# A change to a kernel

A Trainium2 kernel in raw Bass. Each change is traced through the code before it is run; then its result is given, and at the end why.

## The inputs

From the reference program:

~~~python
D_MODEL = 1024
BATCH = 1
SEQ = 512
DEPTH = 2
ATT_HEADS = 8
ATT_KV_GROUPS = 2
ATT_HPG = ATT_HEADS // ATT_KV_GROUPS
HEAD_DIM = 64
D_ATT = ATT_HEADS * HEAD_DIM
D_KV = ATT_KV_GROUPS * HEAD_DIM
N_BRANCH = 3
CMP_LEN = 32
CMP_STRIDE = 16
CMP_HIDDEN = 256
SLC_BLOCK = 64
SLC_TOPN = 16
WINDOW = 512
Q_BLOCK = 128
SEL_FORCE = 1.0e4
REL_BUCKETS = 32
REL_MAX_DIST = 128
GMLP_GROUPS = 4
GMLP_GROUP_DIM = 64
D_GMLP = GMLP_GROUPS * GMLP_GROUP_DIM
GMLP_CHUNK = 128
SSM_HEADS = 4
SSM_HEAD_DIM = 64
D_SSM = SSM_HEADS * SSM_HEAD_DIM
SSM_GROUPS = 2
SSM_STATE = 128
SSM_CONV = 4
SSM_CHUNK = 256
D_XBC = D_SSM + 2 * SSM_GROUPS * SSM_STATE
D_MIX = D_ATT + D_GMLP + D_SSM
D_ATT_IN = D_ATT + 6 * D_KV + ATT_HEADS * N_BRANCH
D_GMLP_IN = 2 * D_GMLP
D_SSM_IN = D_SSM + D_XBC + SSM_HEADS
D_IN = D_ATT_IN + D_GMLP_IN + D_SSM_IN
D_FF = 2816
N_SUB = 3
ALPHA = (2 * DEPTH) ** 0.25
BETA = (8 * DEPTH) ** -0.25
LN_EPS = 1e-5
_first_inputs = first_inputs
D_MIX_2 = D_MODEL
def setup_inputs(seed=0):
    out = dict(first_inputs(seed))
    for name, value in second_inputs(seed + 1).items():
        if name != "x":
            out[name + "_2"] = value
    return out
def setup_inputs(seed=0):
    import zlib
    import numpy as np
    out = dict(_drawn_inputs(seed))
    spreads = {}
    factors = {'dn_norm_g_2': 5.558, 'sc_norm_g_2': 3.063, 'norm2_g_2': 2.956, 'final_norm_g_2': 2.863}
    for name, (base, spread) in spreads.items():
        noise = np.random.default_rng([zlib.crc32(name.encode()), seed]).standard_normal(out[name].shape)
        drawn = base * np.exp(spread * noise) if base else spread * noise
        out[name] = __import__('jax').numpy.asarray(drawn.astype(out[name].dtype))
    for name, factor in factors.items():
        out[name] = (out[name] * factor).astype(out[name].dtype)
    return out
~~~

## The kernel

This version passes the check below. Parts that the changes do not touch are left out, as marked.

~~~python
import math
from collections import namedtuple
from contextlib import ExitStack, contextmanager
import numpy as np
import concourse.bass as bass
from concourse import mybir
F32 = mybir.dt.float32
F32R = mybir.dt.float32r
ALU = mybir.AluOpType
ACT = mybir.ActivationFunctionType
AX = mybir.AxisListType
P = 128
T = 512
# ... lines 14 to 18 left out
DEPTH = 2
ALPHA = (2 * DEPTH) ** 0.25
LN_EPS = 1e-5
RMS_EPS = 1e-6
HEADS, GROUPS, HD = 8, 2, 64
HPG = HEADS // GROUPS
KV = GROUPS * HD
N_BRANCH = 3
CMP_LEN, CMP_STRIDE, CMP_HID = 32, 16, 256
N_CMP = (T - CMP_LEN) // CMP_STRIDE + 1
BUCKETS, MAX_DIST = 32, 128
Q_OFF = 0
KC_OFF = HEADS * HD
VW_OFF = KC_OFF + 5 * KV
GATE_OFF = KC_OFF + 6 * KV
GMLP_OFF = GATE_OFF + HEADS * N_BRANCH
D_GMLP, GG, GGD = 256, 4, 64
Z_OFF = GMLP_OFF + 2 * D_GMLP
D_SSM, SH, SG, NSTATE, SCONV = 256, 4, 2, 128, 4
XBC_OFF = Z_OFF + D_SSM
D_XBC = D_SSM + 2 * SG * NSTATE
XT = D_XBC // P
DT_OFF = XBC_OFF + D_XBC
D_IN = DT_OFF + SH
MASKED = -1.0e30
FLOOR = -1.0e29
DH, DHD, DCONV = 4, 128, 4
DW = DH * DHD
SCW, SCCONV = 512, 3
SCT = SCW // P
W2_COLS = 4 * DW + 2 * DH + 3 * SCW
LEVELS = 7
def rel_bucket_onehot():
    dist = T - 1 - np.arange(T + P)
    n = np.maximum(dist, 0)
    exact = BUCKETS // 2
    nf = np.maximum(n, 1).astype(np.float32)
    large = exact + (np.log(nf / exact) / math.log(MAX_DIST / exact) * (BUCKETS - exact)).astype(np.int32)
    bucket = np.where(n < exact, n, np.minimum(large, BUCKETS - 1))
    out = np.zeros((BUCKETS + 1, T + P), np.float32)
    seen = dist >= 0
    out[bucket[seen], np.nonzero(seen)[0]] = 1
    out[BUCKETS, ~seen] = 1
    return np.roll(out, 1 - P, axis=1)
def triangle():
    return (np.arange(T + P * 3)[None, :] - P * 3 >= np.arange(P)[:, None]).astype(np.float32)
def level_masks():
    i = np.arange(P)
    out = np.zeros((P, LEVELS, P), np.float32)
    for n in range(LEVELS):
        m = 1 << n
        out[:, n, :] = ((i[:, None] // (2 * m) == i[None, :] // (2 * m))
                        & ((i // m) % 2 == 0)[:, None] & ((i // m) % 2 == 1)[None, :])
    return out
class Memory:
    pass
class Ahead:
    def __init__(self, nc, tag, load, slots=2):
        self.landed = [nc.alloc_semaphore(f"{tag}_ahead{s}") for s in range(slots)]
        self.load = lambda sp: load(sp, self.landed)
@contextmanager
def stage(nc, name, signals, ahead=None):
    names = signals.split()
    sems = [nc.alloc_semaphore(f"{name}_{s}") for s in names]
    with nc.Block(name) as block:
        yield block, namedtuple("Signals", names)(*sems)
    nc.clear_and_free_semaphores(sems + (ahead.landed if ahead else []))
    nc.all_engine_barrier()
def const(nc, value, name):
    return nc.inline_tensor(np.ascontiguousarray(value, np.float32), name=name).ap()
def tensors(nc, memory, prefix):
    return lambda name, *shape: memory.enter_context(nc.sbuf_tensor(prefix + name, [P, *shape], F32))
def rounded(nc, memory, prefix):
    return lambda name, *shape: memory.enter_context(nc.sbuf_tensor(prefix + name, [P, *shape], F32R))
def product(pe, out, stationary, moving, first, last):
    (sh, sl), (mh, ml) = stationary, moving
    pe.matmul(out, sh, mh, start=first, stop=False, skip_group_check=True)
    pe.matmul(out, sh, ml, start=False, stop=False, skip_group_check=True)
    return pe.matmul(out, sl, mh, start=False, stop=last, skip_group_check=True)
def low_part(dve, low, value, high):
    return dve.tensor_tensor(low, value, high.bitcast(F32), ALU.subtract)
def chain(engine, sem):
    done = [0]
    def link(instruction):
        done[0] += 1
        instruction.then_inc(sem, 1)
        engine.wait_ge(sem, done[0])
        return instruction
# ... lines 107 to 113 stand in the diff
        onehot, tape, relx, vectors = sb("onehot", T + P), sb("tape", T + P), sb("relx", HEADS), sb("vectors", DEPTH, P)
        ada, part = sb("ada_chunks", 4, DT, T), sb("ada_part", 2, T)
        xT, h, mod = sb("xT", DT, T), sb("h", 4, T), sb("mod", 2 * DT)
        ada_landed = [S.ada0, S.ada1, S.ada2, S.ada3]
        @block.sync
        def _(sp):
            with nc.allow_non_contiguous_dma(reason="one vector as columns"):
                sp.dma_start(M.ccol[:], I.c[0].rearrange("(k p) -> p k", p=P)).then_inc(S.c_landed, 16)
            sp.dma_start(M.ident[:], const(nc, np.eye(P), "c_ident")).then_inc(S.consts, 16)
            sp.dma_start(M.ones[:], const(nc, np.ones((P, P)), "c_ones")).then_inc(S.consts, 16)
            for i in range(TT):
                sp.dma_start(M.xr[:, i, :], I.x[0, i * P:(i + 1) * P, :]).then_inc(S.x_landed, 16)
            for l in range(DEPTH):
                sp.dma_start(vectors[0:72, l, :], I.ada_b[l].rearrange("(r n) -> r n", n=P)).then_inc(S.vectors_landed, 16)
                sp.dma_start(vectors[72:96, l, :], I.ln_g[l].rearrange("s (d n) -> (s d) n", n=P)).then_inc(S.vectors_landed, 16)
# ... lines 129 to 147 stand in the diff
                    pe.wait_ge(S.copied, d - 3)
# ... lines 149 to 154 stand in the diff
            pe.matmul(M.ps[0:HEADS, 4, :], relx[0:BUCKETS + 1, :], onehot[0:BUCKETS + 1, 0:T],
# ... lines 156 to 170 stand in the diff
            act.activation(M.ccol[:], M.ccol[:], ACT.Silu).then_inc(S.c_ready, 1)
            for d in range(DT):
                act.wait_ge(S.turned, d + 1)
                act.copy(xT[:, d, :], M.ps[:, d % 4, :]).then_inc(S.copied, 1)
            for d in range(DT):
                act.wait_ge(S.h_value, d + 1)
                act.copy(M.h_high[:, d, :], h[:, d % 4, :]).then_inc(S.h_high, 1)
        @block.vector
        def _(dve):
            dve.memset(relx[BUCKETS:BUCKETS + 1, :], MASKED).then_inc(S.mask_row, 1)
            dve.wait_ge(S.c_ready, 1)
            link = chain(dve, S.mod_chain)
            def ada_chunk(n):
                dve.wait_ge(ada_landed[n], 16)
                if n >= 2:
# ... lines 186 to 191 stand in the diff
                                             ).then_inc(S.ada_mac if k < DT - 1 else S.ada_partial, 1)
            def columns(n):
                c = order[n]
                dve.wait_ge(S.ada_column, n + 1)
                cols = mod[:, 4 * c:4 * c + 4]
                link(dve.tensor_tensor(cols, M.ps[:, 7, 4 * c:4 * c + 4], M.columns[:, 0, 4 * c:4 * c + 4], ALU.add))
                if c >= 2:
                    link(dve.tensor_scalar(cols, cols, 1.0, None, ALU.add))
            def value(d):
                if d >= 4:
                    dve.wait_ge(S.h_ready, d - 3)
                dve.wait_ge(S.copied, d + 1)
                dve.tensor_scalar(h[:, d % 4, :], xT[:, d, :], mod[:, DT + d:DT + d + 1], mod[:, d:d + 1],
                                  ALU.mult, ALU.add).then_inc(S.h_value, 1)
            def low(d):
# ... lines 207 to 221 stand in the diff
            ada_chunk(2)
            columns(2)
            for d in range(4):
                low(d)
            ada_chunk(3)
            columns(3)
            for d in range(4, DT):
                value(d)
                if d > 4:
                    low(d - 1)
            low(DT - 1)
ADA_SIGNALS = " ada0_landed ada1_landed ada_mac ada_partial ada_column mod_chain mod_ready mod_turned mod_copied mod_stored"
ADA_K = 2
class Ada:
    def __init__(self, M, I, columns, finished):
        self.columns, self.finished = columns, finished
        self.M, self.I, self.pieces = M, I, len(columns) * (DT // ADA_K)
    def load(self, queue, S, n):
        l, c = self.columns[n // (DT // ADA_K)]
        k = ADA_K * (n % (DT // ADA_K))
        src = self.I.ada_w[l].rearrange("(k p) n -> p k n", p=P)[:, k:k + ADA_K, T * c:T * (c + 1)]
        queue.dma_start(self.slots[:, n % 2], src).then_inc([S.ada0_landed, S.ada1_landed][n % 2], 16)
    def sum(self, dve, S, n):
        chunk, k = n // (DT // ADA_K), ADA_K * (n % (DT // ADA_K))
        part = self.part[:, chunk % 2, :]
        dve.wait_ge([S.ada0_landed, S.ada1_landed][n % 2], 16 * (n // 2 + 1))
        if k == 0 and chunk >= 2:
            dve.wait_ge(S.ada_column, chunk - 1)
        for j in range(ADA_K):
            if k + j == 0:
                dve.tensor_scalar(part, self.slots[:, n % 2, j, :], self.M.ccol[:, 0:1], None, ALU.mult).then_inc(S.ada_mac, 1)
            else:
                dve.wait_ge(S.ada_mac, ADA_K * n + j)
                dve.scalar_tensor_tensor(out=part, in0=self.slots[:, n % 2, j, :], scalar=self.M.ccol[:, k + j:k + j + 1],
                                         in1=part, op0=ALU.mult, op1=ALU.add).then_inc(S.ada_mac, 1)
    def columns_pe(self, pe, S, chunk):
        l, c = self.columns[chunk]
        pe.wait_ge(S.ada_mac, DT * (chunk + 1))
        for q in range(T // P):
            mm = pe.matmul(self.M.ps[:, 7, 4 * c + q:4 * c + q + 1], self.part[:, chunk % 2, q * P:(q + 1) * P],
                           self.M.ones[:, 0:1], start=True, stop=True)
        mm.then_inc(S.ada_column, 1)
    def places(self):
        at, out = 0, []
        for part, l, s in self.finished:
            out.append((part, l, s, at))
            at += 16 if part == "shift" else 8
        return out, at
    def finish_dve(self, dve, S):
        M = self.M
        link = chain(dve, S.mod_chain)
        dve.wait_ge(S.ada_column, len(self.columns))
        for part, l, s, at in self.places()[0]:
            shift, scale, gate = (M.ps[:, 7, 24 * s + 8 * w:24 * s + 8 * (w + 1)] for w in range(3))
            bias = [M.columns[:, l, 24 * s + 8 * w:24 * s + 8 * (w + 1)] for w in range(3)]
            first, second = M.mod[:, at:at + 8], M.mod[:, at + 8:at + 16]
            if part == "shift":
                pl, psub = (l, s - 1) if s else (l - 1, 2)
                g = M.columns[:, pl, 72 + 8 * psub:80 + 8 * psub]
                b = M.columns[:, pl, 96 + 8 * psub:104 + 8 * psub]
                link(dve.tensor_tensor(first, scale, bias[1], ALU.add))
                link(dve.scalar_tensor_tensor(out=second, in0=first, scalar=1.0, in1=b, op0=ALU.add, op1=ALU.mult))
                link(dve.scalar_tensor_tensor(out=first, in0=first, scalar=1.0, in1=g, op0=ALU.add, op1=ALU.mult))
                link(dve.tensor_tensor(second, second, bias[0], ALU.add))
                link(dve.tensor_tensor(second, second, shift, ALU.add))
            else:
                weight = 1.0 if s == 1 else 0.5
                link(dve.tensor_tensor(first, gate, bias[2], ALU.add))
                link(dve.tensor_scalar(first, first, 1.0, weight / ALPHA, ALU.add, ALU.mult))
        dve.sem_inc(S.mod_ready, 1)
    def turn_pe(self, pe, S):
        n = self.places()[1]
        pe.wait_ge(S.mod_ready, 1)
        pe.transpose(self.M.ps[0:n, 6, 0:P], self.M.mod[:, 0:n], self.M.ident[:]).then_inc(S.mod_turned, 1)
    def copy_dve(self, dve, S):
        n = self.places()[1]
        dve.wait_ge(S.mod_turned, 1)
        dve.tensor_copy(self.M.mod_rows[0:n, :], self.M.ps[0:n, 6, 0:P]).then_inc(S.mod_copied, 1)
    def store(self, sp, S):
        sp.wait_ge(S.mod_copied, 1)
        for part, l, s, at in self.places()[0]:
            w, n = (slice(0, 2), 16) if part == "shift" else (slice(2, 3), 8)
# ... lines 304 to 307 left out
DOWN_SIGNALS = (" gate_landed vec_landed rows_scaled rows_high rows_split down_done "
                "y_ready z_ready mean_ready square_ready shifted var_ready root_ready rstd_ready value_ready h_ready turned h_high "
                "h_low x_chain out_landed")
class Down:
    SLOTS = 4
    def __init__(self, nc, memory, tag, M, I, boundary, w_down, raw, rows_high, rows_low):
        sb = tensors(nc, memory, tag + "_")
        self.nc, self.M, self.I, self.boundary = nc, M, I, boundary
# ... lines 316 to 325 left out
        M, I, b = self.M, self.I, self.boundary
# ... lines 327 to 380 left out
    def turn_pe(self, pe, S, i):
        if self.boundary.kind == "final":
            return
        pe.wait_ge(S.h_ready, i + 1)
        for d in range(DT):
            mm = pe.transpose(self.M.ps[:, 2 * i + d // 4, (d % 4) * P:(d % 4 + 1) * P],
                              self.ht[:, i, d * P:(d + 1) * P], self.M.ident[:])
        mm.then_inc(S.turned, 1)
    def norm_act(self, act, S):
        M, kind = self.M, self.boundary.kind
# ... lines 391 to 408 left out
    def high_norm(self, act, S, i):
        M = self.M
        act.wait_ge(S.turned, i + 1)
        act.copy(M.h_high[:, :, i * P:(i + 1) * P], M.ps[:, 2 * i:2 * i + 2, :].rearrange("p c (d n) -> p (c d) n", n=P)
                 ).then_inc(S.h_high, 1)
    def low_norm(self, dve, S, i):
        M = self.M
        tokens = slice(i * P, (i + 1) * P)
        dve.wait_ge(S.h_high, i + 1)
        low_part(dve, M.h_low[:, :, tokens], M.ps[:, 2 * i:2 * i + 2, :].rearrange("p c (d n) -> p (c d) n", n=P),
                 M.h_high[:, :, tokens]).then_inc(S.h_low, 1)
    def norm_dve(self, dve, S):
        M, kind = self.M, self.boundary.kind
        rounds = 2 if kind == "ln_rms" else 1
        dve.wait_ge(S.vec_landed, 16 * len(self.vec))
        for i in range(TT):
# ... lines 425 to 455 left out
            if kind == "ln":
                dve.wait_ge(S.shifted, i + 1)
                dve.scalar_tensor_tensor(out=ht, in0=ht, scalar=rstd, in1=self.vec[1][:], op0=ALU.mult, op1=ALU.add
                                         ).then_inc(S.h_ready, 1)
            else:
                dve.scalar_tensor_tensor(out=ht, in0=x, scalar=rstd, in1=self.vec[-1][:], op0=ALU.mult, op1=ALU.mult
                                         ).then_inc(S.h_ready, 1)
# ... lines 463 to 466 left out
    def store_sp(self, sp, S):
        for i in range(TT):
            sp.wait_ge(S.h_ready, i + 1)
# ... lines 470 to 472 left out
class Residual:
    def __init__(self, nc, memory, tag, M, I, layer, sub):
        sb = tensors(nc, memory, tag + "_")
        self.M, self.I, self.layer, self.sub = M, I, layer, sub
# ... lines 477 to 481 left out
        x, M = self.M.xr[:, i, :], self.M
# ... lines 483 to 488 left out
def ffn_load(sp, M, landed, w_gate, w_up, s, n):
    for which, w in enumerate((w_gate, w_up)):
# ... lines 491 to 494 left out
def ffn(nc, M, I, tag, w_gate, w_up, w_down, boundary, mine, ahead=None, ada=None, residual=None):
    signals = ("wide_high wide_split projected silu_done hidden_done "
               "first_high first_split rows0_landed rows1_landed rows2_landed")
    signals += DOWN_SIGNALS + (ADA_SIGNALS if ada else "") + (RESIDUAL_SIGNALS if residual else "")
    with ExitStack() as memory, stage(nc, tag, signals, mine) as (block, S):
        sb, sr = tensors(nc, memory, tag + "_"), rounded(nc, memory, tag + "_")
# ... lines 501 to 504 left out
        down = Down(nc, memory, tag, M, I, boundary, w_down, [rows[:, s, :] for s in range(3)], row_slots(w_high), row_slots(w_low))
        down.rows_landed = [S.rows0_landed, S.rows1_landed, S.rows2_landed]
        down.ht = hid[:, 0:2 * TT, :].rearrange("p (i c) n -> p i (c n)", i=TT)
        res = Residual(nc, memory, tag, M, I, *residual) if residual else None
        if ada:
            ada.slots = rows[:, 0:2].rearrange("p s (k n) -> p s k n", k=ADA_K)
            ada.part = sb("ada_part", 2, T)
# ... lines 512 to 514 left out
        def _(sp):
# ... lines 516 to 523 left out
            if ada:
                ada.store(sp, S)
# ... lines 526 to 535 left out
        if ada:
            @block.gpsimd
            def _(pool):
                for n in range(ada.pieces):
                    if n >= 2:
                        pool.wait_ge(S.ada_mac, ADA_K * (n - 1))
                    ada.load(pool, S, n)
        ada_last = FT - 7
        ada_at = [f * ada.pieces // ada_last for f in range(ada_last + 1)] if ada else None
        ada_chunks = lambda f: [c for c in range(len(ada.columns)) if ada_at[f - 1] < 4 * (c + 1) <= ada_at[f]]
        @block.tensor
        def _(pe):
            for f in range(FT):
# ... lines 549 to 553 left out
                if f == 0:
                    for k in range(DT):
                        pe.wait_ge(S.first_split, k + 1)
                        for which in range(2):
                            mm = product(pe, bank(which), (high[:, which, k], low[:, which, k]),
                                         (M.h_high[:, k, :], M.h_low[:, k, :]), k == 0, k == DT - 1)
                else:
                    pe.wait_ge(S.wide_split, f)
                    for which in range(2):
                        for k in range(DT):
                            mm = product(pe, bank(which), (high[:, which, k], low[:, which, k]),
                                         (M.h_high[:, k, :], M.h_low[:, k, :]), k == 0, k == DT - 1)
                mm.then_inc(S.projected, 1)
                if ada and 1 <= f <= ada_last:
                    for c in ada_chunks(f):
                        ada.columns_pe(pe, S, c)
                if ada and f == ada_last + 2:
                    ada.turn_pe(pe, S)
# ... lines 572 to 619 left out
        def _(dve):
# ... lines 621 to 632 left out
            def ada_pieces(f):
                if ada and 1 <= f <= ada_last:
                    for n in range(ada_at[f - 1], ada_at[f]):
                        ada.sum(dve, S, n)
# ... lines 637 to 641 left out
            for f in range(2, FT):
# ... lines 643 to 647 left out
                if ada and f == ada_last + 2:
                    ada.finish_dve(dve, S)
                if ada and f == ada_last + 4:
                    ada.copy_dve(dve, S)
# ... lines 652 to 671 left out
class Chunks:
    WIDTH = 256
    def __init__(self, nc, memory, tag, M, pieces, landed):
        self.M, self.pieces, self.landed = M, pieces, landed
        self.raw = M.raw[:].rearrange("p s (k n) -> p s k n", k=DT)
        self.high, self.low = (rounded(nc, memory, tag + "_")(name, 2, DT, self.WIDTH) for name in ("w_high", "w_low"))
# ... lines 678 to 709 left out
def project(nc, M, I, tag, chunks, tiles, others=(), mine=None, ahead=None, dve_steps=None, act_steps=None, residual=None):
    last_tile = [max(n for n, t in enumerate(tiles) if t[0] == c) for c in range(len(chunks))]
# ... lines 712 to 716 left out
    with ExitStack() as memory, stage(nc, tag, signals, mine) as (block, S):
        W = Chunks(nc, memory, tag, M, chunks, mine.landed)
        done = {"act": S.act_evacuated, "dve": S.dve_evacuated}
        res = Residual(nc, memory, tag, M, I, *residual) if residual else None
# ... lines 721 to 724 left out
        def _(pool):
            with nc.allow_non_contiguous_dma(reason="small vectors as columns"):
# ... lines 727 to 733 left out
        def _(pe):
            for n, (c, cols, i, _, _) in enumerate(tiles):
# ... lines 736 to 739 left out
                for k in range(DT):
# ... lines 741 to 743 left out
                    if i is None:
                        mm = product(pe, M.ps[:, n % 8, :], w, (M.h_high[:, k, :], M.h_low[:, k, :]), k == 0, k == DT - 1)
                    else:
                        tokens = slice(i * P, (i + 1) * P)
                        mm = product(pe, M.ps[:, n % 8, 0:cols.stop - cols.start],
                                     (M.h_high[:, k, tokens], M.h_low[:, k, tokens]), w, k == 0, k == DT - 1)
                mm.then_inc(S.product, 1)
        @block.scalar
        def _(act):
            W.first_high(act, S)
            W.round_high(act, S, 1)
            for n, (c, _, i, engine, evacuate) in enumerate(tiles):
# ... lines 756 to 764 left out
        def _(dve):
# ... lines 766 to 768 left out
            for n, (c, _, i, engine, evacuate) in enumerate(tiles):
# ... lines 770 to 779 left out
def mixer1_chunks(w_in):
# ... lines 781 to 788 left out
    n = HEADS * N_BRANCH
    return chunks + [[(slice(0, n), w[:, :, GATE_OFF:GATE_OFF + n]), (slice(n, n + SH), w[:, :, DT_OFF:DT_OFF + SH])]]
def mixer1_project(nc, M, A, I, l, mine, ahead, residual):
    chunks = mixer1_chunks(I.w_in[l])
    n_gates = HEADS * N_BRANCH
# ... lines 794 to 842 left out
def mixer1_local(nc, M, A, I, l, mine, ahead):
    with stage(nc, f"local_{l}", "half_used pos_added pre_ready hidden h_turned h_copied keys_ready taps_padded conv_acc conv_done "
# ... lines 845 to 856 left out
        def _(pe):
            for g in range(GG):
                mm = pe.transpose(M.ps[:, 6, g * P:(g + 1) * P], A.ws[:, g, :], M.ident[:])
# ... lines 860 to 877 left out
            for j in range(2):
                pe.wait_ge(S.hidden, j + 1)
                for m in range(2):
                    for g in range(GROUPS):
                        u = 2 * m + g
                        mm = pe.transpose(M.ps[:, 4 + j, N_CMP * u:N_CMP * (u + 1)], A.cmp_x[0:N_CMP, 2 * j + g, m * P:(m + 1) * P],
                                          M.ident[0:N_CMP, 0:N_CMP])
# ... lines 885 to 914 left out
        def _(dve):
# ... lines 916 to 961 left out
            dve.tensor_tensor(A.wsT[:], M.ps[:, 6, :].rearrange("p (g t) -> p g t", g=GG),
                              M.tri[:, 3 * P:4 * P].unsqueeze(1).to_broadcast([P, GG, P]),
# ... lines 964 to 978 left out
            for g in range(GG):
                ps = M.ps[:, 6 + g // 2, (g % 2) * 256:(g % 2) * 256 + 256].rearrange("p (c d) -> p c d", c=TT)
                dve.scalar_tensor_tensor(out=A.mix[:, :, HEADS * HD + GGD * g:HEADS * HD + GGD * (g + 1)], in0=ps,
                                         scalar=A.ws_b[:, g:g + 1], in1=A.uv[:, :, GGD * g:GGD * (g + 1)],
                                         op0=ALU.add, op1=ALU.mult)
def mixer1_compressed(nc, M, A):
    with stage(nc, f"cmp_{A.layer}", "bias_init bias_c scores chain shifted probs normed turned turned_copied pv mixed") as (block, S):
        @block.tensor
        def _(pe):
            def outputs(i):
# ... lines 989 to 991 left out
                for h in range(HEADS):
                    mm = pe.transpose(M.ps[0:N_CMP, 4 * (i % 2) + 1 + h // 4, (h % 4) * P:(h % 4 + 1) * P], A.score_c[:, i, h, :],
                                      M.ident[:])
                mm.then_inc(S.turned, 1)
                pe.wait_ge(S.turned_copied, i + 1)
                for h in range(HEADS):
# ... lines 998 to 1000 left out
            for i in range(TT):
                if i >= 2:
                    pe.wait_ge(S.mixed, i - 1)
                for h in range(HEADS):
# ... lines 1005 to 1017 left out
        def _(dve):
# ... lines 1019 to 1027 left out
            spread = lambda ap: ap.unsqueeze(2).to_broadcast([P, HEADS, N_CMP])
# ... lines 1029 to 1047 left out
            def turn(i):
                if i >= 2:
                    dve.wait_ge(S.pv, i - 1)
                dve.wait_ge(S.turned, i + 1)
                dve.tensor_copy(A.turned_c[0:N_CMP, i % 2, 0:4 * P], M.ps[0:N_CMP, 4 * (i % 2) + 1, :])
                dve.tensor_copy(A.turned_c[0:N_CMP, i % 2, 4 * P:], M.ps[0:N_CMP, 4 * (i % 2) + 2, :]).then_inc(S.turned_copied, 1)
            def outputs(i):
                dve.wait_ge(S.pv, i + 1)
                dve.tensor_copy(A.mix[:, i, 0:HEADS * HD], M.ps[:, 4 * (i % 2) + 3, :]).then_inc(S.mixed, 1)
# ... lines 1057 to 1065 left out
def mixer1_attention(nc, M, A):
    units = [(i, h) for i in range(TT) for h in range(HEADS)]
    N = len(units)
    with stage(nc, f"attn_{A.layer}", "scores score_biased shifted probs turned slc_copied "
# ... lines 1070 to 1074 left out
        def _(pe):
# ... lines 1076 to 1085 left out
            def turn(u):
# ... lines 1087 to 1091 left out
                for j in range(i + 1):
                    pe.transpose(M.ps[:, 6, j * P:(j + 1) * P], A.probs[:, u % 2, 0, j * P:(j + 1) * P], M.ident[:])
                for j in range(i + 1):
                    mm = pe.transpose(M.ps[:, 7, j * P:(j + 1) * P], A.probs[:, u % 2, 1, j * P:(j + 1) * P], M.ident[:])
                mm.then_inc(S.turned, 1)
            def values(u):
# ... lines 1098 to 1104 left out
                for j in range(i + 1):
                    pe.matmul(bank[:, 0:HD], A.turned[:, u % 2, 0, j * P:(j + 1) * P], A.vs[:, j, cols],
                              start=(j == 0), stop=(j == i))
                for j in range(i + 1):
                    mm = pe.matmul(bank[:, HD:2 * HD], A.turned[:, u % 2, 1, j * P:(j + 1) * P], A.vw[:, j, cols],
# ... lines 1110 to 1119 left out
        def _(act):
            def exps(u):
# ... lines 1122 to 1124 left out
                if u >= 2:
                    act.wait_ge(S.turned, u - 1)
# ... lines 1127 to 1130 left out
            def copy(u):
                i, h = units[u]
                act.wait_ge(S.turned, u + 1)
                if u >= 2:
                    act.wait_ge(S.pv, u - 1)
                act.copy(A.turned[:, u % 2, 0, 0:(i + 1) * P], M.ps[:, 6, 0:(i + 1) * P]).then_inc(S.slc_copied, 1)
# ... lines 1137 to 1142 left out
        def _(dve):
# ... lines 1144 to 1157 left out
            def copy(u):
                i, h = units[u]
                dve.wait_ge(S.turned, u + 1)
                if u >= 2:
                    dve.wait_ge(S.pv, u - 1)
                dve.tensor_copy(A.turned[:, u % 2, 1, 0:(i + 1) * P], M.ps[:, 7, 0:(i + 1) * P]).then_inc(S.win_copied, 1)
# ... lines 1164 to 1188 left out
def mixer1_ssd(nc, M, A):
    hpg = SH // SG
    with stage(nc, f"ssd_{A.layer}", "x_turned x_copied sums_col col_copied sums_row cb diff decay weighted "
               "y_ready chain squares_done root_ready") as (block, S):
        tri = lambda k, n0, n1: M.tri[:, 3 * P - k * P + n0:3 * P - k * P + n1]
        steps = [(g, k) for g in range(SG) for k in range(TT)]
        @block.tensor
        def _(pe):
            for c in range(2):
                for i in range(TT):
                    mm = pe.transpose(M.ps[:, c, i * P:(i + 1) * P], A.xbc[:, c, i * P:(i + 1) * P], M.ident[:])
                mm.then_inc(S.x_turned, 1)
            for k in range(TT):
                for j in range(k + 1):
                    mm = pe.matmul(M.ps[:, 2, SH * k:SH * (k + 1)], tri(j, k * P, (k + 1) * P), A.a[:, j, :],
                                   start=(j == 0), stop=(j == k))
            mm.then_inc(S.sums_col, 1)
            for h in range(SH):
                for j in range(TT):
                    mm = pe.matmul(M.ps[:, 4 + h, :], A.a[:, j, h:h + 1].to_broadcast([P, P]), tri(j, 0, T),
# ... lines 1209 to 1247 left out
        def _(dve):
# ... lines 1249 to 1266 left out
            def weigh(n):
# ... lines 1268 to 1270 left out
                link(dve.tensor_tensor(A.decay[:, h, k, k * P:T], A.decay[:, h, k, k * P:T], tri(0, 0, T - k * P), ALU.mult))
# ... lines 1272 to 1279 left out
            out = A.mix[:, :, HEADS * HD + D_GMLP:]
# ... lines 1281 to 1307 left out
def mix_out(nc, M, I, tag, mix, turned, w_out, boundary, mine, ahead):
    n_turned = 0 if turned is None else turned.shape[1]
    n_mix = DT - n_turned
    signals = "mix_turned mix_high mix_ready turned_high turned_ready" + DOWN_SIGNALS
    with ExitStack() as memory, stage(nc, tag, signals, mine) as (block, S):
        sb, sr = tensors(nc, memory, tag + "_"), rounded(nc, memory, tag + "_")
        w_high, w_low = sr("w_high", 4, D), sr("w_low", 4, D)
        slots = lambda w: [w[:, s, :] for s in range(4)]
        down = Down(nc, memory, tag, M, I, boundary, w_out, [out_slot(M, s) for s in range(4)], slots(w_high), slots(w_low))
# ... lines 1317 to 1319 left out
        parts = lambda f: (M.h_high[:, f, :], M.h_low[:, f, :])
# ... lines 1321 to 1329 left out
        def _(pe):
            for i in range(TT):
                for k in range(n_mix):
                    mm = pe.transpose(M.ps[:, 2 * i + k // 4, (k % 4) * P:(k % 4 + 1) * P], mix[:, i, k * P:(k + 1) * P], M.ident[:])
# ... lines 1334 to 1345 left out
        def _(act):
# ... lines 1347 to 1349 left out
            for i in range(TT):
                act.wait_ge(S.mix_turned, i + 1)
                act.copy(M.h_high[:, 0:n_mix, tokens(i)], bank(i)).then_inc(S.mix_high, 1)
            rows(1)
            if n_turned:
                act.copy(M.h_high[:, n_mix:, :], turned[:]).then_inc(S.turned_high, 1)
# ... lines 1356 to 1359 left out
        def _(dve):
# ... lines 1361 to 1366 left out
            for i in range(TT):
                dve.wait_ge(S.mix_high, i + 1)
                low_part(dve, M.h_low[:, 0:n_mix, tokens(i)], bank(i), M.h_high[:, 0:n_mix, tokens(i)]).then_inc(S.mix_ready, 1)
            rows(1)
            if n_turned:
                dve.wait_ge(S.turned_high, 1)
                low_part(dve, M.h_low[:, n_mix:, :], turned[:], M.h_high[:, n_mix:, :]).then_inc(S.turned_ready, 1)
# ... lines 1374 to 1380 left out
def mixer1(nc, M, I, l, mine, ahead):
    with ExitStack() as outer:
# ... lines 1383 to 1386 left out
        with ExitStack() as memory:
            sb = tensors(nc, memory, f"a{l}_")
            M.bias = sb("bias", HEADS, T)
# ... lines 1390 to 1393 left out
            A.gates = sb("gates", TT, HEADS * N_BRANCH)
# ... lines 1395 to 1399 left out
            with ExitStack() as inner:
# ... lines 1401 to 1419 left out
            with ExitStack() as inner:
                sb = tensors(nc, inner, f"a{l}_")
                A.bias_c, A.score_c = sb("bias_c", TT, HEADS, N_CMP), sb("score_c", TT, HEADS, N_CMP)
                A.turned_c, A.denom_c = sb("turned_c", 2, HEADS * P), sb("denom_c", TT, HEADS)
                mixer1_compressed(nc, M, A)
            with ExitStack() as inner:
                sb = tensors(nc, inner, f"a{l}_")
                A.score, A.probs, A.turned = sb("score", 2, 2, T), sb("probs", 2, 2, T), sb("turned", 2, 2, T)
                A.top, A.shift, A.sums, A.denom = (sb(x, n, 2) for x, n in (("top", 2), ("shift", 2), ("sums", 4), ("denom", 4)))
                mixer1_attention(nc, M, A)
            with ExitStack() as inner:
# ... lines 1431 to 1451 left out
def mixer2_project(nc, M, A, I, l, mine, ahead):
# ... lines 1453 to 1504 left out
    if l == 0:
        others += [(dst[:], const(nc, value, name)) for dst, value, name in (
            (M.sum_sel, sum_selectors(), "c_sum"), (M.spread_sel, spread_selectors(), "c_spread"),
            (M.levels, level_masks(), "c_levels"), (M.mask_neg, (triangle()[:, 3 * P:4 * P] - 1) * 1e30, "c_mask"))]
    project(nc, M, I, f"proj2_{l}", mixer2_chunks(I.w_in_2[l]), tiles, others=others, mine=mine, ahead=ahead,
            dve_steps=dve_steps, act_steps=act_steps)
def mixer2_norms(nc, M, A):
    with stage(nc, f"norms2_{A.layer}", "square_ready square_used summed root_ready inverse_ready spread scaled act_chain dve_chain "
# ... lines 1513 to 1599 left out
def mixer2_delta(nc, M, A):
    with stage(nc, f"delta_{A.layer}", "sums chain gains gain_exp g_rows diff decay rows_exp q_scaled kk qk "
               "lt_ready qk_ready k_turned v_turned nat_ready masked t1 t1_copied x_up xy_ready u_ready w_ready u_copied w_copied "
               "ws v_new o o_copied s_add s_ready root_in root_ready prep_free") as (block, S):
        tri = M.tri[:, 3 * P:4 * P]
# ... lines 1605 to 1614 left out
        def _(pe):
            pe.matmul(M.ps[:, 7, 0:16], tri, g_all, start=True, stop=True)
            pe.matmul(M.ps[:, 7, 16:32], M.ones[:], g_all, start=True, stop=True).then_inc(S.sums, 1)
            for i in range(TT):
                if i >= 1:
                    pe.wait_ge(S.diff, i)
                for h in range(DH):
                    mm = pe.matmul(head(M.ps[:, 0], h), g_all[:, DH * i + h:DH * i + h + 1].to_broadcast([P, P]), tri,
# ... lines 1623 to 1626 left out
                for h in range(DH):
                    pe.matmul(head(M.ps[:, 1], h), beta_all[:, DH * i + h:DH * i + h + 1].to_broadcast([P, P]), M.ident[:],
# ... lines 1629 to 1639 left out
                for h in range(DH):
                    mm = pe.transpose(head(M.ps[:, 4], h), tok(k, h, i), M.ident[:])
# ... lines 1642 to 1644 left out
                for h in range(DH):
                    mm = pe.transpose(head(M.ps[:, 5], h), tok(v, h, i), M.ident[:])
                mm.then_inc(S.v_turned, 1)
            pe.wait_ge(S.prep_free, TT)
            for n in range(LEVELS):
                for i in range(TT):
# ... lines 1651 to 1653 left out
                    for h in range(DH):
                        mm = pe.matmul(head(M.ps[:, 2 * i], h), head(A.BT[:, i], h), head(X[:, i], h) if n else M.ident[:],
# ... lines 1656 to 1719 left out
        def _(dve):
# ... lines 1721 to 1750 left out
            for n in range(LEVELS):
                mask = M.levels[:, n, :].unsqueeze(1).to_broadcast([P, DH, P])
                eye = M.ident[:].unsqueeze(1).to_broadcast([P, DH, P])
# ... lines 1754 to 1802 left out
def mixer2(nc, M, I, l, mine, ahead):
    with ExitStack() as outer:
# ... lines 1805 to 1809 left out
        with ExitStack() as memory:
            sb = tensors(nc, memory, f"b{l}_")
            A.qkv, A.silz = sb("qkv", 3 * DH, T), sb("silz", TT, DW)
            A.g, A.beta, A.norm_g = sb("g", TT, DH), sb("beta", TT, DH), sb("norm_g", DHD)
            with ExitStack() as inner:
# ... lines 1815 to 1824 left out
            with ExitStack() as inner:
# ... lines 1826 to 1833 left out
def program(nc, I, out):
    with ExitStack() as memory:
        sb, sr = tensors(nc, memory, "m_"), rounded(nc, memory, "m_")
        M = Memory()
        M.xr = sb("xr", TT, D)
        M.h_high, M.h_low = sr("h_high", DT, T), sr("h_low", DT, T)
        M.ident, M.tri, M.ones = sb("ident", P), sb("tri", T + 3 * P), sb("ones", P)
        M.raw = sb("raw", 2, 2 * D)
        M.stat, M.nmean, M.rstd = sb("stat", 16), sb("nmean", TT), sb("rstd", 2 * TT)
        M.ps = memory.enter_context(nc.psum_tensor("m_ps", [P, 8, T], F32))
        wide = lambda tag, l, n: ffn_ahead(nc, M, f"{tag}_{l}", I.ffn_w1[l, n], I.ffn_w3[l, n])
        wide2 = lambda l: ffn_ahead(nc, M, f"ffn3_{l}", I.ffn_w_gate_2[l], I.ffn_w_up_2[l])
        with ExitStack() as inner:
            sb = tensors(nc, inner, "m_")
            M.ccol, M.columns, M.mod, M.mod_rows = sb("ccol", DT), sb("columns", DEPTH, 120), sb("mod", 72), sb("mod_rows", P)
            M.tape_dram = nc.dram_tensor("bias_tape", [HEADS, P, T + P], F32, kind="Internal").ap()
            M.bias_dram = bass.AP(tensor=M.tape_dram.tensor, offset=0, ap=[[T + P - 1, P], [P * (T + P), HEADS], [1, T]])
            M.mod_dram = nc.dram_tensor("modulation", [DEPTH, 3, 3, D], F32, kind="Internal").ap()
            ffn_first = wide("ffn0", 0, 0)
            setup(nc, M, I, ffn_first)
            for l in range(DEPTH):
# ... lines 1855 to 1858 left out
                ffn(nc, M, I, f"ffn0_{l}", I.ffn_w1[l, 0], I.ffn_w3[l, 0], I.ffn_w2[l, 0], Boundary("ln", l, 0),
                    ffn_first, project_ahead, ada=Ada(M, I, columns, finished), residual=None if first else (l - 1, 2))
                ffn_second = wide("ffn2", l, 1)
                mixer1(nc, M, I, l, project_ahead, ffn_second)
                if first:
                    after = ffn_first = wide("ffn0", 1, 0)
                    boundary = Boundary("ln", l, 2)
                    ada = Ada(M, I, [(0, 16), (0, 17)] + [(1, c) for c in range(6)],
                              [("gate", 0, 2), ("shift", 1, 0), ("gate", 1, 0)])
                else:
                    after = chunks_ahead(nc, M, "proj2_0", mixer2_chunks(I.w_in_2[0]))
                    boundary = Boundary("ln_rms", l, 2, I.norm1_g_2[0])
                    ada = Ada(M, I, [(1, 16), (1, 17)], [("gate", 1, 2)])
                ffn(nc, M, I, f"ffn2_{l}", I.ffn_w1[l, 1], I.ffn_w3[l, 1], I.ffn_w2[l, 1], boundary, ffn_second, after,
                    ada=ada, residual=(l, 1))
        sb = tensors(nc, memory, "m_")
        M.sum_sel, M.spread_sel = sb("sum_sel", 7 * 32), sb("spread_sel", 4, P)
        M.levels, M.mask_neg = sb("levels", LEVELS, P), sb("mask_neg", P)
        for l in range(DEPTH):
            last = l == DEPTH - 1
# ... lines 1879 to 1886 left out
_NAMES = ["x", "c", "rel_bias", "ada_w", "ada_b", "ln_g", "ln_b", "ffn_w1", "ffn_w3", "ffn_w2", "w_in", "w_out",
# ... lines 1888 to 1903 left out
~~~

## The check

Each version is built for the chip and then run in the instruction-level simulator with its race detector on. The run must end, and the outputs must be finite and agree with the reference within bounds. A version can fail by a data race, a semaphore race, a deadlock, NaN or inf, wrong values, a read of memory that it has not written, or a refusal by the build. The simulator fills memory that was never written with NaN and refuses most reads of bytes that still belong to an earlier tile. The race detector takes semaphore waits and drains, with what follows from them, as order. Queue order serves between TensorE's matmuls and transposes, except in the row-tile case below; on another engine it does not order a compute instruction's write after an earlier compute instruction's read, whatever the distance. It also counts as data races, when nothing orders them, two engines on one PSUM bank and 32-partition quadrant, reads included; two matmuls from different row tiles of one tiling mode into one bank and quadrant; and two Pool instructions in which different Q7 cores both read or both write the same 16 partitions, the cores being counted from each operand's start partition. A wait on an engine's compute instruction covers its earlier compute instructions. Most reads of SBUF or PSUM bytes last written under another tensor's name are refused, padding included.

## Change 1, to the kernel above

~~~diff
--- before.py
+++ after.py
@@ -107,7 +107,7 @@
     return link
 def setup(nc, M, I, ahead):
     order = [2, 0, 3, 1]
-    with stage(nc, "setup", "consts onehot x_landed rel_landed mask_row turned copied tape_ready tape_copied "
+    with stage(nc, "setup", "consts tri_landed onehot x_landed rel_landed mask_row turned copied tape_ready tape_copied "
                "tape_stored c_landed c_ready vectors_landed vectors_turned vectors_copied "
                "ada0 ada1 ada2 ada3 ada_mac ada_partial ada_column mod_chain mod_ready h_value h_high h_ready") as (block, S), ExitStack() as memory:
         sb = tensors(nc, memory, "s_")
@@ -129,19 +129,21 @@
                 sp.dma_start(vectors[96:120, l, :], I.ln_b[l].rearrange("s (d n) -> (s d) n", n=P)).then_inc(S.vectors_landed, 16)
             sp.dma_start(onehot[0:BUCKETS + 1, :], const(nc, rel_bucket_onehot(), "c_bucket")).then_inc(S.onehot, 16)
             sp.dma_start(relx[0:BUCKETS, :], I.rel_bias).then_inc(S.rel_landed, 16)
-            sp.dma_start(M.tri[:], const(nc, triangle(), "c_tri")).then_inc(S.consts, 16)
+            sp.dma_start(M.tri[:], const(nc, triangle(), "c_tri")).then_inc(S.tri_landed, 16)
             sp.wait_ge(S.tape_copied, 2)
             sp.dma_start(M.tape_dram, tape[0:HEADS, :].unsqueeze(1).to_broadcast([HEADS, P, T + P])).then_inc(S.tape_stored, 16)
             ahead.load(sp)
+            sp.wait_ge(S.tri_landed, 16)
             sp.wait_ge(S.tape_stored, 16)
         @block.gpsimd
         def _(pool):
             for n, c in enumerate(order):
-                pool.dma_start(ada[:, n], I.ada_w[0].rearrange("(k p) n -> p k n", p=P)[:, :, T * c:T * (c + 1)]
-                               ).then_inc(ada_landed[n], 16)
+                for k in (0, 4):
+                    pool.dma_start(ada[:, n, k:k + 4], I.ada_w[0].rearrange("(k p) n -> p k n", p=P)[:, k:k + 4, T * c:T * (c + 1)]
+                                   ).then_inc(ada_landed[n], 16)
         @block.tensor
         def _(pe):
-            pe.wait_ge(S.consts, 48)
+            pe.wait_ge(S.consts, 32)
             pe.wait_ge(S.x_landed, 16 * TT)
             for d in range(DT):
                 if d >= 4:
@@ -149,6 +151,17 @@
                 for i in range(TT):
                     mm = pe.transpose(M.ps[:, d % 4, i * P:(i + 1) * P], M.xr[:, i, d * P:(d + 1) * P], M.ident[:])
                 mm.then_inc(S.turned, 1)
+            pe.wait_ge(S.vectors_landed, 16 * 3 * DEPTH)
+            for l in range(DEPTH):
+                mm = pe.transpose(M.ps[:, 6, P * l:P * l + 120], vectors[0:120, l, :], M.ident[0:120, 0:120])
+            mm.then_inc(S.vectors_turned, 1)
+            def ada_column(n):
+                c = order[n]
+                pe.wait_ge(S.ada_partial, n + 1)
+                for q in range(T // P):
+                    mm = pe.matmul(M.ps[:, 7, 4 * c + q:4 * c + q + 1], part[:, n % 2, q * P:(q + 1) * P], M.ones[:, 0:1], start=True, stop=True)
+                mm.then_inc(S.ada_column, 1)
+            ada_column(0)
             pe.wait_ge(S.onehot, 16)
             pe.wait_ge(S.rel_landed, 16)
             pe.wait_ge(S.mask_row, 1)
@@ -156,15 +169,8 @@
                       start=True, stop=True).then_inc(S.tape_ready, 1)
             pe.matmul(M.ps[0:HEADS, 5, 0:P], relx[0:BUCKETS + 1, :], onehot[0:BUCKETS + 1, T:T + P],
                       start=True, stop=True).then_inc(S.tape_ready, 1)
-            pe.wait_ge(S.vectors_landed, 16 * 3 * DEPTH)
-            for l in range(DEPTH):
-                mm = pe.transpose(M.ps[:, 6, P * l:P * l + 120], vectors[0:120, l, :], M.ident[0:120, 0:120])
-            mm.then_inc(S.vectors_turned, 1)
-            for n, c in enumerate(order):
-                pe.wait_ge(S.ada_partial, n + 1)
-                for q in range(T // P):
-                    mm = pe.matmul(M.ps[:, 7, 4 * c + q:4 * c + q + 1], part[:, n % 2, q * P:(q + 1) * P], M.ones[:, 0:1], start=True, stop=True)
-                mm.then_inc(S.ada_column, 1)
+            for n in range(1, 4):
+                ada_column(n)
         @block.scalar
         def _(act):
             act.wait_ge(S.c_landed, 16)
@@ -186,6 +192,8 @@
                     dve.wait_ge(S.ada_column, n - 1)
                 dve.tensor_scalar(part[:, n % 2, :], ada[:, n, 0, :], M.ccol[:, 0:1], None, ALU.mult).then_inc(S.ada_mac, 1)
                 for k in range(1, DT):
+                    if k == 4:
+                        dve.wait_ge(ada_landed[n], 32)
                     dve.wait_ge(S.ada_mac, n * (DT - 1) + k)
                     dve.scalar_tensor_tensor(out=part[:, n % 2, :], in0=ada[:, n, k, :], scalar=M.ccol[:, k:k + 1],
                                              in1=part[:, n % 2, :], op0=ALU.mult, op1=ALU.add
@@ -207,15 +215,15 @@
                 dve.wait_ge(S.h_high, d + 1)
                 low_part(dve, M.h_low[:, d, :], h[:, d % 4, :], M.h_high[:, d, :]).then_inc(S.h_ready, 1)
             ada_chunk(0)
-            dve.wait_ge(S.tape_ready, 2)
-            dve.tensor_copy(tape[0:HEADS, 0:T], M.ps[0:HEADS, 4, :]).then_inc(S.tape_copied, 1)
-            dve.tensor_copy(tape[0:HEADS, T:T + P], M.ps[0:HEADS, 5, 0:P]).then_inc(S.tape_copied, 1)
             dve.wait_ge(S.vectors_turned, 1)
             dve.tensor_copy(M.columns[:], M.ps[:, 6, 0:DEPTH * P].rearrange("p (l n) -> p l n", l=DEPTH)[:, :, 0:120]
                             ).then_inc(S.vectors_copied, 1)
             dve.wait_ge(S.vectors_copied, 1)
             columns(0)
             ada_chunk(1)
+            dve.wait_ge(S.tape_ready, 2)
+            dve.tensor_copy(tape[0:HEADS, 0:T], M.ps[0:HEADS, 4, :]).then_inc(S.tape_copied, 1)
+            dve.tensor_copy(tape[0:HEADS, T:T + P], M.ps[0:HEADS, 5, 0:P]).then_inc(S.tape_copied, 1)
             columns(1)
             for d in range(4):
                 value(d)
~~~

### Trace

1. The hunks, in order.
 - Signals: adds semaphore `tri_landed` to stage `setup`.
 - SP: the `M.tri` load now increments `tri_landed` instead of `consts`; SP gains a wait on it.
 - Pool: each `ada[:, n]` load (4 chunks) becomes two loads, k 0..3 and k 4..7, both incrementing `ada_landed[n]`.
 - PE start: the `consts` wait falls from 48 to 32.
 - PE middle: the vector transposes (bank 6) and `ada_column(0)` (bank 7) move ahead of the tape matmuls (banks 4 and 5).
 - PE end: the loop runs for n = 1..3.
 - DVE in `ada_chunk`: a wait of 32 on `ada_landed[n]` at k == 4.
 - DVE order: the tape copies move from after `ada_chunk(0)` to after `ada_chunk(1)`.

2. `consts`. The increments left are `M.ident` +16 and `M.ones` +16, so the total is 32. `pe.wait_ge(S.consts, 32)` takes the full total, so both have landed before the first transpose reads `M.ident[:]` and before `ada_column` reads `M.ones[:, 0:1]`. Does anything printed in setup read `M.tri`? The visible PE, ACT and DVE code does not. Later stages do, and `sp.wait_ge(S.tri_landed, 16)` precedes the end of the block and the barrier, so the load is complete and its semaphore is waited on before `clear_and_free_semaphores`. One DMA feeds it, so 16 is its full count. This place is closed.

3. PE order against DVE order, as a cycle question. PE does the x transposes (`copied` from ACT), then waits `vectors_landed` 16*3*2 = 96. SP issues 3 loads for each of 2 layers, which is 96. It transposes into bank 6 and increments `vectors_turned`. `ada_column(0)` waits `ada_partial` >= 1, which DVE gives at the end of `ada_chunk(0)`. That chunk needs `c_ready` from ACT and the Pool loads, neither of which needs PE. DVE then waits `vectors_turned` 1 (already given) and `ada_column` 1 (next on PE), and runs `ada_chunk(1)`. It then waits `tape_ready` 2, which PE gives after `ada_column(0)` once `onehot`, `rel_landed` and `mask_row` have arrived. `mask_row` comes from the first DVE instruction, and the two loads are issued by SP before its `tape_copied` wait. PE then waits `ada_partial` 2, already given by `ada_chunk(1)`. For n = 2 DVE waits `ada_column` >= 1 and for n = 3 it waits >= 2; both counts precede those chunks. SP's `tape_copied` 2 follows the moved copies. There is no cycle.

4. PSUM banks under the new order. `ada_column(0)` writes bank 7 columns 8..11 (c = 2), and `columns(0)` reads them after `ada_column` 1. Could `ada_column(1)` (columns 0..3, same bank) run beside that read? It waits `ada_partial` 2, whose increment DVE issues after `columns(0)`; its bank read is linked through `mod_chain` with a wait. The read has therefore finished. Likewise `ada_column(2)` waits for partial 3, which comes after `columns(1)`. DVE reads bank 6 for `M.columns` after `vectors_turned`, and PE writes bank 6 no more in the printed setup lines. The tape copies read banks 4 and 5 after both `tape_ready` increments. ACT reads banks 0..3 only. Disjoint banks, or the waits above, settle this.

5. `part` reuse. `ada_chunk(2)` overwrites slot 0 after `ada_column` >= 1, and chunk 3 overwrites slot 1 after >= 2. PE increments that count on the last matmul of each group, covering its earlier reads. `ada_mac` still gains 7 per chunk: k = 0 gives one, k = 1..6 give six, and k = 7 goes to `ada_partial`. The wait at k is n * 7 + k, which is 1..7 for n = 0, 15..21 for n = 2 and 22..28 for n = 3. The inserted wait alters none of these.

6. The split loads. For n = 0, c = 2, Pool issues two DMAs back to back:
 `for k in (0, 4): pool.dma_start(ada[:, n, k:k + 4], ...).then_inc(ada_landed[n], 16)`
 Nothing on Pool waits between them. Both target disjoint halves of `ada[:, 0]`, with matching [128, 4, 512] shapes. The total on `S.ada0` is 32, and DVE waits on it in two places: `dve.wait_ge(ada_landed[n], 16)` at the chunk's start, and 32 at k == 4.

7. Does a value of 16 prove that k 0..3 landed? The Trainium skill's DMA page states that a Pool-issued DMA posts its 16 as sixteen separate +1s, one per SDMA engine, and that engines finish independently. With both halves in flight, engines 0..7 may have posted for both loads (16 in all) while engines 8..15 have posted for neither. The same page warns of exactly this: two DMAs in flight on one semaphore let an intermediate wait pass before the earlier one has fully landed. The wait of 16 can thus be met by increments of either DMA.

8. Could anything order the two loads instead? Issue on one queue would be the candidate, but the page says DMAs on the same queue are not ordered in completion. The DVE's preceding `c_ready` wait concerns `c_landed`, not `ada`. For n = 0 no other wait stands before `dve.tensor_scalar(part[:, n % 2, :], ada[:, n, 0, :], ...)`. The reads at k = 1, 2 and 3 have only `ada_mac`, DVE's own count. The read of `ada[:, 0, 0..3]` is therefore unordered with the first load's writes.

9. The second half. At k == 4 the wait of 32 is the full sum, so both DMAs are complete and `ada[:, n, 4..7]` is safe. This also shows that only the intermediate threshold is at fault. The middle chunk n = 1 and the last chunk n = 3 use `ada1` and `ada3` with the same pair, so each of the four chunks has the same ambiguous wait. By contrast, the multi-load semaphores printed in setup, `x_landed`, `vectors_landed` and `consts`, are waited at their totals.

10. Remaining places. `ada_column` as a closure reads `part` and `M.ones`, defined earlier. Its matmul operands are the old ones: stationary [128,128], moving [128,1], an fp32 PSUM output. The semaphore count grows by one. The growth is negligible, and no SBUF is added.

11. Weighing. The banks, counts and progress hold. The certain fault is the wait of 16 on `ada_landed[n]` while two unordered DMAs both increment it. The detector judges order rather than the timing of one run, and this wait can be met by different increments, which is a semaphore race on the very first chunk. The unordered read of `ada` is its consequence and would be the second name for the failure. The forecast is a semaphore race.

Verdict before the run: it fails with a semaphore race (chance of passing: 5 in 100).

### Result

The version failed with a semaphore race.

~~~text
SemaphoreRace: DVE (I-194) waits for semaphore $118 setup_ada0 >= 16, which can be met by Pool (I-77) (incremented it to 16) and also by Pool (I-78) (incremented it to 32): on hardware the wait may pass after either.
~~~

## Trying a fix

Steps 6 to 8 found it: Pool's I-77 and I-78 are the two halves of `ada[:, 0]`, both counted on `setup_ada0`, and I-194 is DVE's wait for 16. Each half needs its own semaphore, in all four chunks; waiting for 32 at once would undo the split.

~~~diff
--- before.py
+++ after.py
@@ -110,5 +110,5 @@
     with stage(nc, "setup", "consts tri_landed onehot x_landed rel_landed mask_row turned copied tape_ready tape_copied "
                "tape_stored c_landed c_ready vectors_landed vectors_turned vectors_copied "
-               "ada0 ada1 ada2 ada3 ada_mac ada_partial ada_column mod_chain mod_ready h_value h_high h_ready") as (block, S), ExitStack() as memory:
+               "ada0 ada1 ada2 ada3 late0 late1 late2 late3 ada_mac ada_partial ada_column mod_chain mod_ready h_value h_high h_ready") as (block, S), ExitStack() as memory:
         sb = tensors(nc, memory, "s_")
         onehot, tape, relx, vectors = sb("onehot", T + P), sb("tape", T + P), sb("relx", HEADS), sb("vectors", DEPTH, P)
@@ -116,4 +116,5 @@
         xT, h, mod = sb("xT", DT, T), sb("h", 4, T), sb("mod", 2 * DT)
         ada_landed = [S.ada0, S.ada1, S.ada2, S.ada3]
+        late_landed = [S.late0, S.late1, S.late2, S.late3]
         @block.sync
         def _(sp):
@@ -141,5 +142,5 @@
                 for k in (0, 4):
                     pool.dma_start(ada[:, n, k:k + 4], I.ada_w[0].rearrange("(k p) n -> p k n", p=P)[:, k:k + 4, T * c:T * (c + 1)]
-                                   ).then_inc(ada_landed[n], 16)
+                                   ).then_inc((late_landed if k else ada_landed)[n], 16)
         @block.tensor
         def _(pe):
@@ -194,5 +195,5 @@
                 for k in range(1, DT):
                     if k == 4:
-                        dve.wait_ge(ada_landed[n], 32)
+                        dve.wait_ge(late_landed[n], 16)
                     dve.wait_ge(S.ada_mac, n * (DT - 1) + k)
                     dve.scalar_tensor_tensor(out=part[:, n % 2, :], in0=ada[:, n, k, :], scalar=M.ccol[:, k:k + 1],
~~~

Each of the eight semaphores now has one DMA and one wait for its full 16, so no other load can meet a wait, and `ada[:, n, 0:4]` and `ada[:, n, 4:8]` are each ordered before their reads. All are waited for before the stage clears them. The stage takes four more semaphores, a small risk. A second fault behind the first is possible, but the moved PE and DVE work showed no cycle or bank clash. Chance of passing: 94 in 100.

The patched version passed the check.

The run confirms that the wait of 16 on the shared semaphore was the fault and that the check finds no second one behind it; the patched version was not run on a chip. The patch cures the fault: DVE still starts on k 0..3 without waiting for k 4..7. It costs four semaphores and gives up no part of the change. The moved PE and DVE work passed only together with the rest.

## Why change 1 failed

The rule that decides the case: for a wait for at least a count of DMA increments, an increment that the wait does not count is safe only when it is ordered after the wait or after the increments that are counted. The second load's increments are ordered after neither. In the kernel before the change, one load fed each semaphore, so 16 was the full count.

A chip could read stale data here: the Trainium skill's DMA page records stale reads on trn2 from two in-flight DMAs sharing one semaphore. This kernel itself was not run there.

The trace in hindsight. Step 7 decided it. Step 8 rightly ruled out queue order, and step 9 correctly cleared the wait at 32, which is the full sum. The recounts of steps 2, 3 and 5 hold. The unordered read that step 11 named as the consequence is gone in the patched version. That version keeps the moved tape copies, the moved transposes and `tri_landed`, so its pass bears out steps 2 to 5 for the check.

To carry over. When several DMAs in flight together increment one semaphore, as after one DMA is split, check every wait on it: a wait for the full total proves that all have landed, and a wait for one load's share does not prove that this load has. A wait for an earlier part needs a semaphore of its own, or the later increments must be ordered after that wait or after the increments that it counts.
